# A change to a kernel

A Trainium2 kernel in raw Bass. Each change is traced through the code before it is run; then its result is given, and at the end why.

## The inputs

From the reference program:

~~~python
D_MODEL = 1024
BATCH = 1
SEQ = 512
DEPTH = 2
GRID_W = 64
CTX_LEN = 256
D_MIX = D_MODEL
BRANCH_W = D_MIX // 2
A_HEADS = 8
A_QK = BRANCH_W // (2 * A_HEADS)
A_V = 2 * A_QK
CONV_W = 3
C_HEADS = 8
C_HEAD_DIM = BRANCH_W // C_HEADS
NA_KH = 8
NA_KW = 16
D_GROUPS = 8
D_GROUP_W = BRANCH_W // D_GROUPS
Q_BLOCK = 128
ROPE_BASE = 10000.0
EPS = 1e-6
N_EVEN = (DEPTH + 1) // 2
N_ODD = DEPTH // 2
EVEN_IN = 8 * BRANCH_W
ODD_IN = 6 * BRANCH_W
N_MIXERS = 2
N_ATTN_LAYERS = (DEPTH + 1) // 2
N_SGU_LAYERS = DEPTH // 2
N_HEADS = 16
N_KV_HEADS = 4
HEAD_DIM = 64
Q_PER_KV = N_HEADS // N_KV_HEADS
WINDOW = 128
BLOCK = 128
Q_DIM = N_HEADS * HEAD_DIM
KV_DIM = N_KV_HEADS * HEAD_DIM
QKV_DIM = Q_DIM + 2 * KV_DIM
ALIBI_MAX_BIAS = 8.0
CHUNK = 128
SGU_HALF = 3 * D_MODEL
N_SGU_GROUPS = 8
SGU_GROUP_DIM = SGU_HALF // N_SGU_GROUPS
D_FF = 2816
CONV_WIDTH = 3
_drawn_inputs = setup_inputs
def setup_inputs(seed=0):
    out = dict(first_inputs(seed))
    for name, value in second_inputs(seed + 1).items():
        if name != "x":
            out[name + "_2"] = value
    return out
def setup_inputs(seed=0):
    import zlib
    import numpy as np
    out = dict(_drawn_inputs(seed))
    spreads = {}
    factors = {'lam_a': 8.0,
     'rpb_c': 6.061,
     'sgu_ln_g_2': 4.099,
     'sgu_ln_b_2': 8.0,
     'sgu_b_s_2': 2.931,
     'ffn_conv_b_2': 3.935}
    for name, (base, spread) in spreads.items():
        noise = np.random.default_rng([zlib.crc32(name.encode()), seed]).standard_normal(out[name].shape)
        drawn = base * np.exp(spread * noise) if base else spread * noise
        out[name] = __import__('jax').numpy.asarray(drawn.astype(out[name].dtype))
    for name, factor in factors.items():
        out[name] = (out[name] * factor).astype(out[name].dtype)
    return out
~~~

## The kernel

This version passes the check below. Parts that the changes do not touch are left out, as marked.

~~~python
import math
from contextlib import ExitStack
import numpy as np
import concourse.bass as bass
from concourse import mybir
from concourse.alu_op_type import AluOpType as ALU
ACT = mybir.ActivationFunctionType
AX = mybir.AxisListType.X
F32 = mybir.dt.float32
F32R = mybir.dt.float32r
ds = bass.ds
P = 128
D = 1024
KT = D // P
TX, TC = 512, 256
TA = TX + TC
WORK = 32768
RING = 3
A_HEADS, A_QK = 8, 32
# ... lines 20 to 26 left out
EPS = 1e-6
# ... lines 28 to 30 left out
def _params():
    at = 0
# ... lines 33 to 47 left out
FIRST, WIDTH_OF = {}, []
# ... lines 49 to 52 left out
def build_kernel(nc, dram, out):
    with ExitStack() as ctx:
# ... lines 55 to 61 left out
        whi = sb("whi", [P, RING, 2048])
        ring_at = (nc.sbuf_base + 31) // 32 * 32
        raw = sb("raw", [P, RING, 2048])
        wlo = nc.alloc_sbuf_tensor_at("wlo", [P, RING, 2048], F32, offset=ring_at)
        mats = sb("mats", [P, 4, P])
        ident, ones, blk, rot = (mats[:, i, :] for i in range(4))
        wave = sb("wave", [P, 2, 512])
# ... lines 69 to 73 left out
        root = sb("root", [P, 6])
# ... lines 75 to 77 left out
        eps = sb("eps", [P, 1])
        bq8 = sb("bq8", [P, 8])
        lam4 = sb("lam4", [P, 4])
# ... lines 81 to 84 left out
        hroot = nc.alloc_sbuf_tensor_at("hroot", [P, 4, 6, 2], F32, offset=temp_at + 4 * 1600)
# ... lines 86 to 91 left out
        stat = sb("stat", [P, 96])
        ps = ctx.enter_context(nc.psum_tensor("ps", [P, 8, 512], F32))
        def place(name, at, shape, dtype=F32):
            return nc.alloc_sbuf_tensor_at(name, [P, *shape], dtype, offset=work_at + 4 * at)
        def parts(name, at, shape):
            return place(name, at, shape, F32R)
        def par(name, i, n=1):
            return pc[:, ds(PARAMS[name][0] + i, n)]
        h1hi, h1lo = parts("h1hi", 0, [KT, TA]), parts("h1lo", 6144, [KT, TA])
        cx = place("ctx", 12288, [KT, TC])
        A0 = 14336
# ... lines 103 to 108 stand in the diff
        sgb = place("sgb", A0 + 17000, [TA])
        y1, y1c = place("y1", A0, [KT, TX]), place("y1c", A0 + 16384, [KT, TC])
        mod_w = [place("mod_w0", 0, [6, 2048]), place("mod_w1", A0, [6, 2048])]
# ... lines 112 to 118 stand in the diff
        oq, ok = place("oq", A0, [4, TX]), place("ok", A0 + 2048, [4, TA])
        ov = place("ov", A0 + 5120, [6, 512])
        ogn, ogd, oud, oot = (place(k, A0 + 8192 + i * 2048, [4, TX]) for i, k in enumerate(("ogn", "ogd", "oud", "oot")))
        o1hi, o1lo = parts("o1hi", 0, [KT, TX]), parts("o1lo", 4096, [KT, TX])
        dft = place("dft", 0, [2, 4, TX])
        four = place("four", 4096, [4, 1024])
        bias_t = [place(f"bias_t{i}", 10240 + i * 960, [15, 64]) for i in range(2)]
        h2hi, h2lo = parts("h2hi", 0, [KT, TX]), parts("h2lo", 4096, [KT, TX])
        y2, ywo = place("y2", 0, [KT, TX]), place("ywo", 8192, [KT, TX])
# ... lines 128 to 136 left out
        ESTK, OSTK, SSTK = ([(FIRST[k] + 1 + i) % RING for i in range(2)] for k in ("out0", "out1", "wo"))
        sq = [temp[:, i * TA:(i + 1) * TA] for i in range(2)]
        acc = temp[:, 2 * TA:3 * TA]
# ... lines 140 to 142 left out
        rx, rc, sums = ps[:, 7, :], ps[:, 6, TC:2 * TC], ps[:, 6, 48:54]
# ... lines 144 to 147 left out
        panel_done = sem("panel_done")
        params_in, consts_in, x_in, out_done = sem("params_in"), sem("consts_in"), sem("x_in"), sem("out_done")
# ... lines 150 to 155 left out
        NORM = {k: i for i, k in enumerate(NORMS)}
# ... lines 157 to 170 left out
        n_hi = {k: sem(f"{k}_hi") for k in NORMS if "pre" in k}
        n_ok = {k: sem(f"{k}_done") for k in NORMS}
        e_free, zed, cb_in, sg_in, b_free = (sem(n) for n in ("e_free", "z_made", "cb_copied",
                                                              "gate_b_made", "b_made"))
        rot_mm, rot_done = sem("rotated"), sem("rope_done")
# ... lines 176 to 183 stand in the diff
        o_free = sem("odd_free")
        fo = {k: sem(f"fourier_{k}") for k in ("const", "half", "copied", "full", "out")}
        y_free = {k: sem(f"{k}_free") for k in ("out0", "out1", "wo", "ffn0_out", "sgu_out", "ffn1_out")}
        v_free, kdup = sem("v_copied"), sem("k_doubled")
        alibi_ready, dist_in = sem("alibi_ready"), sem("dist_in")
        swa_even = sem("swa_even_heads")
        sa = {k: sem(f"swa_{k}") for k in ("scores", "negmax", "exp", "probs", "transposed",
                                           "copied", "pv", "out", "hi", "lo", "mixed")}
        ff = [{k: sem(f"ffn{i}_{k}") for k in ("scaled", "tap", "taps", "gelu", "gated")} for i in range(2)]
# ... lines 193 to 201 stand in the diff
            sp.dma_start(x[:], dram["xT"]).then_inc(x_in, 16)
            sp.dma_start(cx[:], dram["ctxT"]).then_inc(x_in, 16)
            sp.dma_start(mats[:], dram["mats"]).then_inc(params_in, 16)
            def load(phase, k, n):
                if n >= RING:
                    sp.wait_ge(panel_done, n - RING + 1)
                sp.dma_start(raw[:, n % RING, 0:WIDTH_OF[n]], dram[phase][k, :, :])\
# ... lines 209 to 218 left out
            sp.dma_start(wave[:], dram["wave"]).then_inc(consts_in, 16)
            sp.dma_start(small[:], dram["dft64"]).then_inc(consts_in, 16)
            sp.dma_start(mask64[:], dram["mask64"]).then_inc(consts_in, 16)
            for e in range(2, 16):
                load("even", e, e)
                if e in MOD1_AFTER:
                    m = MOD1_AFTER.index(e)
                    if m:
                        sp.wait_ge(mod_used, 12 + m)
                    sp.dma_start(mraw[:], dram["mod1"][m, :, :]).then_inc(mod1_in, 16)
            sp.wait_ge(mod_used, 24)
            sp.dma_start(wst[:], dram["wsT"]).then_inc(late_in, 16)
            sp.dma_start(bsb[:], dram["bs"]).then_inc(late_in, 16)
            for phase, count, width in PHASES[1:]:
                p0 = FIRST[phase]
# ... lines 234 to 240 stand in the diff
                        sp.wait_ge(sa["scores"], 16)
                    load(phase, k, n)
            for kt in range(KT):
                sp.wait_ge(n_ok["ffnpost1"], kt + 1)
                sp.dma_start(out[:, kt, :], x[:, kt, :]).then_inc(out_done, 16)
            sp.wait_ge(out_done, 16 * KT)
        @block.tensor
        def _(pe):
            def r(ap):
                return ap.bitcast(F32R)
# ... lines 251 to 262 left out
            def feature_panel(n, banks, cbank, hi, lo, kts=range(KT)):
# ... lines 264 to 269 left out
                last.then_inc(panel_done, 1)
            def paced_panel(n, banks, cbank, hi, lo, parts_made, kts=range(KT)):
# ... lines 272 to 281 left out
                last.then_inc(panel_done, 1)
            def paced_pair(n, hi, lo, parts_made):
                pe.wait_ge(split_done, n + 2)
                for kt in range(KT):
                    pe.wait_ge(parts_made, kt + 1)
                    for i in range(2):
                        for j in range(2):
                            last = x_part(n + i, 2 * i + j, j, kt, hi, lo, kt == 0, kt == KT - 1)
                        if kt == KT - 1:
                            last.then_inc(panel_done, 1)
# ... lines 292 to 327 left out
            def mod_columns(layer, k):
                pe.wait_ge(mod_rows, 12 * layer + k + 1)
                for j in range(2):
                    at = 64 * layer + 4 * k + 2 * j
# ... lines 332 to 346 left out
            def sums_added(key):
# ... lines 348 to 350 left out
                column_sums(sq[1], range(4), False, True).then_inc(n_mm, 1)
            def spread(key, tiles):
# ... lines 353 to 357 left out
            def ctx_sums(i):
# ... lines 359 to 361 left out
                column_sums(sq[1], range(4, 6), False, True).then_inc(c_mm, 1)
# ... lines 363 to 368 left out
            def transposed(o, in_):
                return pe.transpose(o, in_, ident)
# ... lines 371 to 381 left out
            def even_panel(e):
                s = e % 2
                if e in (4, 6, 8):
                    pe.wait_ge(e_free, e)
                elif e >= 10:
                    pe.wait_ge((zed, b_free)[s], (e - 8) // 2)
                elif e in (2, 3):
                    pe.wait_ge(e_free, e - 1)
                if e in (4, 5):
                    token_panel(e, 3 * s, 6, h1hi, h1lo)
                elif e == 0:
# ... lines 393 to 395 left out
            even_panel(0)
            even_panel(1)
            pe.wait_ge(mod_ready, 2)
            for k in range(8, 12):
# ... lines 400 to 411 stand in the diff
            def stacked_product(o, slot, q_at, width, k_at, n):
# ... lines 413 to 470 stand in the diff
                    last = pe.matmul(ps[:, 4, 16 * t + 2 * c:16 * t + 2 * c + 2], sq[t % 2][:, c * P:(c + 1) * P],
                                     blk[:, 0:P:64], start=True, stop=True)
                last.then_inc(ea["sums"], 1)
            for t in range(4):
                pe.wait_ge(ea["inverse"], t + 1)
                if t >= 2:
                    pe.wait_ge(ea["normed"], t - 1)
# ... lines 478 to 482 left out
                last.then_inc(ea["spread"], 1)
# ... lines 484 to 519 left out
            last.then_inc(panel_done, 1)
# ... lines 521 to 618 left out
            def swa_scores(u):
# ... lines 620 to 622 left out
                k0 = 0 if n else P
# ... lines 624 to 727 left out
        def _(act):
            order = [0, 0]
            def step(ins):
                order[1] += 1
                ins.then_inc(act_order, 1)
                act.wait_ge(act_order, order[0] + order[1])
            def tell(ins, done, value):
                ins.then_inc(done, 1)
                act.wait_ge(done, value)
            def copy(o, in_, func=ACT.Identity, **kw):
                return act.activation(o, in_, func, **kw)
# ... lines 739 to 753 left out
            def norm_root(key, tiles=range(4)):
                act.wait_ge(n_mm, 2 * NORM[key] + 1)
                tell(copy(root[:, tiles[0]:tiles[-1] + 1], sums[:, tiles[0]:tiles[-1] + 1], ACT.Sqrt, bias=eps[:, 0:1],
                          scale=1.0 / D), n_rt, 2 * NORM[key] + 1)
# ... lines 758 to 760 left out
            def hi_parts(key, hi, layer, ctx_too):
                for kt in range(KT):
                    full = sq[kt % 2]
# ... lines 764 to 767 left out
            def scaled_parts(key, after, gain):
                for kt in range(KT):
                    act.wait_ge(n_ok[after], kt + 1)
                    copy(h2hi[:, kt, :], x[:, kt, :], scale=gain(kt)).then_inc(n_hi[key], 1)
# ... lines 772 to 776 left out
            def mod_row(layer, k):
# ... lines 778 to 781 left out
                copy(rows[k % 2], mod_bank(layer, k)).then_inc(mod_rows, 1)
# ... lines 783 to 797 left out
            def features_out(n, s, o, co, func=ACT.Identity, scale=1.0):
                act.wait_ge(panel_done, n + 1)
                step(copy(co, ps[:, 4 + s, :].rearrange("p (j n) -> p j n", j=2), func, scale=scale))
                return copy(o, ps[:, 2 * s:2 * s + 2, :], func, scale=scale)
            for e in range(8):
                s = e % 2
                if e // 2 == 2:
                    act.wait_ge(panel_done, e + 1)
# ... lines 806 to 818 left out
            for j in range(4):
                e = 8 + 2 * j
                act.wait_ge(panel_done, e + 1)
                step(copy(eob[:, j, TX:TA], ps[:, 4, 0:TC]))
                tell(copy(eob[:, j, 0:TX], ps[:, 0, :]), cb_in, j + 1)
                mod_row(1, MOD1_AFTER.index(e))
                act.wait_ge(panel_done, e + 2)
                if j:
                    act.wait_ge(b_free, j)
# ... lines 828 to 899 stand in the diff
                    n, s = FIRST[phase] + k, k % 2
                    act.wait_ge(panel_done, n + 1)
                    for j in range(2):
                        kw = dict(bias=par(bias, 2 * k + j)) if bias else {}
                        square(norm, 2 * k + j, ps[:, 2 * s + j, :], **kw)
                    if bias:
                        step(copy(dst[:, 2 * k, 0:TX], ps[:, 2 * s, :], bias=par(bias, 2 * k)))
                        last = copy(dst[:, 2 * k + 1, 0:TX], ps[:, 2 * s + 1, :], bias=par(bias, 2 * k + 1))
# ... lines 908 to 911 left out
            for k in range(4):
                n, s = FIRST["out0"] + k, k % 2
                if k < 3:
                    act.wait_ge(panel_done, n + 1)
# ... lines 916 to 919 left out
                if k == 3:
                    copy(y1[:, 6:8, 0:TX], ps[:, 2:4, :]).then_inc(y_free["out0"], 1)
                    norm_root("post0")
                    act.wait_ge(panel_done, n + 1)
# ... lines 924 to 934 left out
            def odd_out(k):
                b, s = k // 2, k % 2
                act.wait_ge(panel_done, FIRST["odd"] + k + 1)
                if b == 3:
                    at = (2, 5)[s]
                    last = copy(ov[:, :, s * 256:(s + 1) * 256].rearrange("p (b t) n -> p b t n", t=2),
                                ps[:, at:at + 3, :].rearrange("p b (t n) -> p b t n", t=2))
                else:
                    at = ((0, 2), (4, 0), (2, 0), None, (0, 2), (4, 0))[b][s]
# ... lines 944 to 988 left out
            def odd_exp(u):
# ... lines 990 to 992 left out
                scr = ps[:, 2 * (u % 2):2 * (u % 2) + 2, :].rearrange("p b n -> p (b n)")
                act.activation(oprob[u % 4][:, :], scr[:, 0:TA], ACT.Exp, bias=stat[:, 8 + u % 4:9 + u % 4],
                               accum_out=stat[:, 16 + u % 4:17 + u % 4]).then_inc(oa["exp"], 1)
# ... lines 996 to 1022 left out
            for k in range(5):
                act.wait_ge(q_scaled, k + 1)
                dst = sq8[:, 2 * k:2 * k + 2, :] if k < 4 else sk2[:]
                for j in range(2):
                    ins = copy(dst[:, j, :], dst[:, j, :],
                               bias=bq8[:, 2 * k + j:2 * k + j + 1] if k < 4 else par("b_qkv", 8 + j),
                               scale=0.125 if k < 4 else 1.0)
# ... lines 1030 to 1034 left out
            def swa_exp(u):
                k0 = 0 if u % 4 else P
# ... lines 1037 to 1040 left out
                for q in range(4):
                    act.activation(
                        sprob[u % 4][:, q, k0:256],
                        ps[:, 2 * (u % 2) + q // 2, q % 2 * 256 + k0:q % 2 * 256 + 256], ACT.Exp,
                        bias=stat[:, 32 + o + q:33 + o + q], accum_out=stat[:, 48 + o + q:49 + o + q])\
                        .then_inc(sa["exp"], 1)
                copy(stat[:, 64 + o:68 + o], stat[:, 64 + o:68 + o], ACT.Exp).then_inc(sa["exp"], 1)
            def swa_copy(u):
# ... lines 1049 to 1051 left out
                k0 = 0 if u % 4 else 1
# ... lines 1053 to 1064 left out
            def swa_hi(g):
# ... lines 1066 to 1068 left out
                for half in range(2):
                    r0 = 64 * half
# ... lines 1071 to 1140 left out
        def _(dve):
            order = [0, 0]
            def step(ins):
                order[1] += 1
                ins.then_inc(dve_order, 1)
                dve.wait_ge(dve_order, order[0] + order[1])
            def tell(ins, done, value):
                ins.then_inc(done, 1)
                dve.wait_ge(done, value)
            def split_at(n):
                if n < N_PANELS:
                    slot, width = n % RING, WIDTH_OF[n]
# ... lines 1153 to 1175 left out
            def pre_norm(key, ctx_too, hi, lo, mul, shift):
                dve.wait_ge(n_mm, 2 * NORM[key] + 2)
                per = 2 if ctx_too else 1
                def low(kt):
                    full = sq[kt % 2]
# ... lines 1181 to 1187 left out
                for kt in range(KT):
                    full = sq[kt % 2]
# ... lines 1190 to 1216 left out
            def normed(key, y, kt, mul):
# ... lines 1218 to 1220 left out
            def post_norm(key, y, copied, mul):
                norm_inverse(key)
                dve.wait_ge(y_free[copied], KT if y is y2 else 4)
# ... lines 1224 to 1226 left out
            def post_then_scaled(post, y, copied, mul, pre, gain):
# ... lines 1228 to 1233 left out
                dve.wait_ge(y_free[copied], KT if y is y2 else 4)
# ... lines 1235 to 1251 left out
            def modulation(layer, a, b, count):
                cols = ps[:, 6, 64 * layer:64 * layer + 48].rearrange("p (k c) -> p k c", c=2)
# ... lines 1254 to 1265 left out
            input_scale(0)
            pre_norm("pre0", True, h1hi, h1lo, lambda kt, c: amul[:, kt, c:c + 1],
                     lambda kt, c: modc[0][:, kt, c:c + 1])
            for n in range(2, 4):
                split_at(n)
# ... lines 1271 to 1284 stand in the diff
                step(dve.tensor_scalar(ycv[:, 0:769], zpad[:, 1:770], cw[1], None, ALU.mult))
                for a in (0, 2):
                    step(dve.scalar_tensor_tensor(out=ycv[:, 0:769], in0=zpad[:, a:a + 769], scalar=cw[a],
                                                  in1=ycv[:, 0:769], op0=ALU.mult, op1=ALU.add))
                dve.wait_ge(sg_in, j + 1)
                step(dve.tensor_tensor(sgb[:, TX:TA], sgb[:, TX:TA], ps[:, 5, 0:TC], ALU.mult))
# ... lines 1291 to 1350 stand in the diff
                dve.tensor_copy(hwide[:, t, :, :].rearrange("p c (a n) -> p c a n", a=2),
                                hroot[:, t, :, :].unsqueeze(3).broadcast_to([P, 6, 2, 64])).then_inc(ea["inverse"], 1)
            for t in range(2, 4):
                split_tensor(h1hi, h1lo, np.s_[:, 4 + t, :], eob[:, t, :], ea["mixed"], t + 1)
            for t in range(4):
                dve.wait_ge(ea["spread"], t + 1)
# ... lines 1357 to 1360 left out
                split_tensor(h1hi, h1lo, np.s_[:, t, :], ega[:, t, :], ea["mixed"], t + 5)
# ... lines 1362 to 1396 left out
            dve.wait_ge(panel_done, FIRST["odd"] + 12)
            step(dve.memset(sq[0], 0.0))
            for s in range(2):
                other = 64 - 64 * s
                dve.tensor_copy(wlo[other:other + 64, OSTK[s], TA:2 * TA].bitcast(F32R), sq[0][other:other + 64, :])\
                    .then_inc(oa["zeroed"], 1)
            for f in range(4):
                dve.wait_ge(fo["full"], f + 1)
                tell(dve.tensor_tensor(ogd[:, f, :], ogd[:, f, :], ps[:, 4 + f, :], ALU.mult), fo["out"], f + 1)
            def odd_max(u):
# ... lines 1407 to 1413 left out
                scr = ps[:, b:b + 2, :].rearrange("p b n -> p (b n)")
# ... lines 1415 to 1429 left out
                split_tensor(o1hi, o1lo, np.s_[:, 4 + t, :], ogd[:, t, :], oa["mixed"], t + 1)
            for t in range(4):
                step(dve.tensor_tensor(oot[:, t, :], oot[:, t, :], ogn[:, t, :], ALU.mult))
                split_tensor(o1hi, o1lo, np.s_[:, t, :], oot[:, t, :], oa["mixed"], t + 5)
# ... lines 1434 to 1461 left out
            def swa_max(u):
                g, n = u // 4, u % 4
                k0 = 0 if n else P
                o = 4 * (u % 4)
                dve.wait_ge(sa["scores"], u + 1)
                scr = ps[:, 2 * (u % 2):2 * (u % 2) + 2, :].rearrange("p b (q n) -> p (b q) n", q=2)[:, :, k0:256]
# ... lines 1468 to 1477 left out
                    split_tensor(h2hi, h2lo, np.s_[:, t, :], so[:, t, :], sa["mixed"], t + 1)
            swa_max(0)
            swa_max(1)
            for u in range(16):
                if u + 2 < 16:
                    swa_max(u + 2)
                k0 = 0 if u % 4 else P
# ... lines 1485 to 1554 left out
            dve.wait_ge(sg["root"], 1)
# ... lines 1556 to 1563 left out
            def mix(k):
                s = k % 2
                for j in range(2):
# ... lines 1567 to 1574 left out
                    mixed = ps[:, 4 + 2 * s + j, :].rearrange("p (c n) -> p c n", c=4)
# ... lines 1576 to 1580 left out
            for k in range(12):
                split_at(p0 + k + 2)
                dve.wait_ge(panel_done, p0 + k + 1)
# ... lines 1584 to 1594 left out
        def _(pool):
            pool.wait_ge(late_in, 32)
            pool.affine_select(out=wst[:], in_=wst[:], compare_op=ALU.is_ge, fill=0.0, base=0,
                               pattern=[[0, SG_GROUPS], [1, P]], channel_multiplier=-1).then_inc(sg["ws"], 1)
            def lo_part(done, count, hi, full, out):
# ... lines 1600 to 1614 stand in the diff
                v = bias_t[h % 2][:]
                pool.tensor_tensor(v, v, mask64[:].unsqueeze(1).broadcast_to([P, 15, 64]), ALU.add)\
                    .then_inc(oa["bias"], 1)
                pool.wait_ge(oa["bias"], h + 1)
                a, s, t = h % 2 * 64, h % 2, h // 2
                pool.wait_ge(oa["hi"], 3 * (h + 1))
                lo_part(oa["lo"], 2 * h + 1, whi[a:a + 64, OSTK[s], 0:TX], oq[a:a + 64, t, :],
                        whi[64 - a:128 - a, OSTK[s], 0:TX])
                lo_part(oa["lo"], 2 * h + 2, wlo[a:a + 64, OSTK[s], 0:TA], ok[a:a + 64, t, :],
# ... lines 1624 to 1630 left out
            for g in range(KV_HEADS):
                s = g % 2
                pool.wait_ge(sa["hi"], 3 * (g + 1))
                for half in range(2):
                    r0, r1, cols = 64 * half, 64 - 64 * half, slice(half * 1024, half * 1024 + 1024)
# ... lines 1636 to 1638 left out
def _constants():
# ... lines 1640 to 1643 left out
    rot = np.zeros((P, P), f)
# ... lines 1645 to 1653 left out
    wave = np.stack([np.cos(ang.astype(np.float64)), np.sin(ang.astype(np.float64))], 1).astype(f)
# ... lines 1655 to 1662 left out
    scale = 1 / math.sqrt(TX * 64)
# ... lines 1664 to 1678 left out
def _panels(w, cols=256):
# ... lines 1680 to 1690 left out
def kernel(**inputs):
# ... lines 1692 to 1716 left out
    part = [w[:, i * 512:(i + 1) * 512] for i in range(8)]
# ... lines 1718 to 1739 left out
~~~

## The check

Each version is built for the chip and then run in the instruction-level simulator with its race detector on. The run must end, and the outputs must be finite and agree with the reference within bounds. A version can fail by a data race, a semaphore race, a deadlock, NaN or inf, wrong values, a read of memory that it has not written, or a refusal by the build. The simulator fills memory that was never written with NaN and refuses most reads of bytes that still belong to an earlier tile. The race detector takes semaphore waits and drains, with what follows from them, as order. Queue order serves between TensorE's matmuls and transposes, except in the row-tile case below; on another engine it does not order a compute instruction's write after an earlier compute instruction's read, whatever the distance. It also counts as data races, when nothing orders them, two engines on one PSUM bank and 32-partition quadrant, reads included; two matmuls from different row tiles of one tiling mode into one bank and quadrant; and two Pool instructions in which different Q7 cores both read or both write the same 16 partitions, the cores being counted from each operand's start partition. A wait on an engine's compute instruction covers its earlier compute instructions. Most reads of SBUF or PSUM bytes last written under another tensor's name are refused, padding included.

## Change 1, to the kernel above

~~~diff
--- before.py
+++ after.py
@@ -103,6 +103,7 @@
         eq, ek = place("eq", A0, [4, TA]), place("ek", A0 + 3072, [4, TA])
         ev = place("ev", A0 + 6144, [6, 512])
         hwide = place("hwide", A0, [4, 6, P])
+        eql, ekl = parts("eql", A0, [4, TA]), parts("ekl", A0 + 3072, [4, TA])
         ega, eob, eot = (place(k, A0 + 9216 + i * 3072, [4, TA]) for i, k in enumerate(("ega", "eob", "eot")))
         zpad = place("zpad", A0 + 15360, [776])
         ycv = place("ycv", A0 + 16200, [776])
@@ -112,7 +113,7 @@
         rows_t = place("rows", A0 + 17800, [512])
         rows = [rows_t[0:2, i * 256:(i + 1) * 256] for i in range(2)]
         atx = [place(f"atx{i}", i * 3072, [6, 512]) for i in range(2)]
-        atc = [place(f"atc{i}", 6144 + i * 512, [2, 256]) for i in range(2)]
+        ept = [place(f"ept{i}", i * 768, [6, P]) for i in range(4)]
         prob = [place(f"prob{i}", 7168 + i * 1536, [2, TA]) for i in range(3)]
         prob.append(temp[:, 0:2 * TA].rearrange("p (m n) -> p m n", m=2))
         oprob = [place(f"oprob{i}", 7168 + i * 768, [TA]) for i in range(4)]
@@ -176,8 +177,8 @@
         mod_in, mod1_in, mod_used, late_in = ([sem(f"mod_in{i}") for i in range(6)], sem("mod1_in"),
                                                 sem("mod_used"), sem("late_in"))
         ea = {k: sem(f"even_{k}") for k in ("scores", "negmax", "exp", "probs", "transposed",
-                                            "copied", "pv", "out", "zeroed", "hi", "lo", "sq", "sums", "root", "inverse", "spread",
-                                            "normed", "mixed", "lam", "lam_exp")}
+                                            "copied", "pv", "out", "hi", "lo", "sq", "sums", "var", "root",
+                                            "inverse", "spread", "normed", "mixed", "lam", "lam_exp")}
         oa = {k: sem(f"odd_{k}") for k in ("scores", "negmax", "exp", "probs", "transposed",
                                            "copied", "pv", "out", "zeroed", "hi", "lo", "bias_in", "bias", "mixed",
                                            "biased")}
@@ -193,9 +194,14 @@
         q_scaled, u_scaled = sem("qk_scaled"), sem("sgu_u_scaled")
         sg = {k: sem(f"sgu_{k}") for k in ("v", "moments", "root", "normed", "gelu", "gated",
                                            "rowsum", "ws", "rows_copied", "uhalf")}
+        EVEN_UNITS = [(hp, t, a) for hp in range(4) for t in range(6) for a in range(2)]
+        EVEN_MOVES = [2 if t < 4 else 1 for _, t, _ in EVEN_UNITS]
+        moved = [sum(EVEN_MOVES[:u]) for u in range(len(EVEN_UNITS) + 1)]
+        ROPE = [(side, j) for j in range(4) for side in range(2)]
         block = ctx.enter_context(nc.Block())
         def mod_bank(layer, k):
-            return ps[0:2, 5 if layer == 0 and k < 8 else 7, 0:256]
+            at = 256 * layer
+            return ps[0:2, 6 if layer else 5 if k < 8 else 7, at:at + 256]
         @block.sync
         def _(sp):
             sp.dma_start(pc[:], dram["params"]).then_inc(params_in, 16)
@@ -234,7 +240,7 @@
                 for k in range(count):
                     n = p0 + k
                     if (phase, k) == ("out0", 1):
-                        sp.wait_ge(ea["scores"], 96)
+                        sp.wait_ge(ea["scores"], 48)
                     elif (phase, k) == ("out1", 1):
                         sp.wait_ge(oa["scores"], 32)
                     elif (phase, k) == ("wo", 1):
@@ -400,12 +406,18 @@
                 mod_panel(0, k)
                 mod_columns(0, k)
             for e in range(2, 16):
+                if 4 <= e < 12:
+                    side, j = ROPE[e - 4]
+                    pe.wait_ge(e_free, 2 * side + j // 2 + 1)
+                    if e > 4:
+                        pe.wait_ge(rot_done, e - 4)
+                    pe.matmul(ps[:, 7, :], rot, (eq, ek)[side][:, j, 0:TX], start=True, stop=True).then_inc(rot_mm, 1)
                 even_panel(e)
                 if e in MOD1_AFTER:
                     m = MOD1_AFTER.index(e)
-                    if m == 1:
+                    if m == 0:
                         pe.wait_ge(mod_ready, 4)
-                    if m:
+                    else:
                         mod_columns(1, m - 1)
                     mod_panel(1, m)
             mod_columns(1, 11)
@@ -413,58 +425,68 @@
                 q = r(whi[:, slot, q_at:q_at + P])
                 pe.matmul(o, q, r(wlo[:, slot, k_at:k_at + n]), start=True, stop=False)
                 return pe.matmul(o, q, r(wlo[:, slot, width + k_at:width + k_at + n]), start=False, stop=True)
+            def even_scores(u):
+                hp, t, a = EVEN_UNITS[u]
+                b, slot, at = 3 * (u % 2), ESTK[hp // 2], hp % 2 * TA
+                if t == 0 and a == 0:
+                    pe.wait_ge(ea["lo"], 2 * (hp + 1))
+                if u >= 2:
+                    pe.wait_ge(ea["exp"], 2 * (u - 1))
+                def term(o, m, i, k0, n):
+                    rows = slice(64 * a + 32 * m, 64 * a + 32 * m + 32)
+                    q = (whi[rows, slot, at + t * P:at + t * P + P], eql[rows, hp, t * P:(t + 1) * P])[i == 2]
+                    k = (wlo[rows, slot, at + k0:at + k0 + n], ekl[rows, hp, k0:k0 + n])[i == 1]
+                    return pe.matmul(o, r(q), r(k), start=i == 0, stop=i == 2)
+                if t < 4:
+                    for i in range(3):
+                        term(ps[:, b + 1, 0:256], 0, i, 512, 256)
+                    for i in range(3):
+                        term(ps[:, b, :], 0, i, 0, 512)
+                        term(ps[:, b + 2, :], 1, i, 256, 512)
+                    for i in range(3):
+                        last = term(ps[:, b + 1, 256:512], 1, i, 0, 256)
+                else:
+                    for i in range(3):
+                        for m in range(2):
+                            last = term(ps[:, b + m, 0:256], m, i, 512, 256)
+                last.then_inc(ea["scores"], 1)
+            def even_pv(p, half):
+                hp, t, _ = EVEN_UNITS[2 * p]
+                kts = (range(3 * half, 3 * half + 3), range(4 + half, 5 + half))[t >= 4]
+                if half == 0:
+                    pe.wait_ge(ea["copied"], moved[2 * p + 2])
+                    if t == 4:
+                        pe.wait_ge(ea["out"], 2 * hp + 1)
+                    elif t == 0 and hp:
+                        pe.wait_ge(ea["out"], 2 * hp)
+                for kt in kts:
+                    for a in range(2):
+                        h = 2 * hp + a
+                        last = pe.matmul(ps[64 * a:64 * a + 64, 7, t % 4 * P:t % 4 * P + P], ev[:, kt, h * 64:h * 64 + 64],
+                                         ept[(2 * p + a) % 4][:, kt, :], start=kt == (0 if t < 4 else 4), stop=kt == 5)
+                if half:
+                    last.then_inc(ea["pv"], 1)
+            def even_transposes(u, kts, n):
+                if n:
+                    pe.wait_ge(ea["copied"], n)
+                for i, kt in enumerate(kts):
+                    at = kt * P if EVEN_UNITS[u][1] < 4 else (kt - 4) * P
+                    last = transposed(ps[:, 6, i * P:(i + 1) * P], prob[u % 4][:, 0, at:at + P])
+                last.then_inc(ea["transposed"], 1)
             pe.wait_ge(b_free, 4)
-            for t in range(8):
-                if t >= 2:
-                    pe.wait_ge(rot_done, t - 1)
-                src = (eq, ek)[t // 4]
-                pe.matmul(ps[:, t % 2, :], rot, src[:, t % 4, 0:TX], start=True, stop=True).then_inc(rot_mm, 1)
-            pe.wait_ge(rot_done, 8)
-            units = [(h, t) for h in range(A_HEADS) for t in range(6)]
-            def even_scores(v):
-                h, t = units[v // 2]
-                m, b = v % 2, 2 * (v % 2)
-                if v % 12 == 0:
-                    pe.wait_ge(ea["lo"], 3 * (h + 1))
-                if v >= 2:
-                    pe.wait_ge(ea["exp"], v - 1)
+            even_scores(0)
+            even_scores(1)
+            for u, (hp, t, a) in enumerate(EVEN_UNITS):
+                if u + 2 < len(EVEN_UNITS):
+                    even_scores(u + 2)
+                pe.wait_ge(ea["probs"], u + 1)
                 if t < 4:
-                    stacked_product(ps[:, b, :], ESTK[h % 2], m * TA + t * P, TA, 0, TX)
-                    last = stacked_product(ps[:, b + 1, 0:TC], ESTK[h % 2], m * TA + t * P, TA, TX, TC)
-                else:
-                    last = stacked_product(ps[:, b, 0:TC], ESTK[h % 2], m * TA + t * P, TA, TX, TC)
-                last.then_inc(ea["scores"], 1)
-            def even_pv(h, part):
-                if part == 0:
-                    pe.wait_ge(ea["copied"], 6 * h + 6)
-                    if h >= 1:
-                        pe.wait_ge(ea["out"], h)
-                if part < 3:
-                    for kt in range(2 * part, 2 * part + 2):
-                        pe.matmul(ps[0:64, 6, :], ev[:, kt, h * 64:h * 64 + 64], atx[h % 2][:, kt, :],
-                                  start=kt == 0, stop=kt == 5)
-                    return
-                for kt in range(2):
-                    last = pe.matmul(ps[0:64, 7, 0:TC], ev[:, 4 + kt, h * 64:h * 64 + 64], atc[h % 2][:, kt, :],
-                                     start=kt == 0, stop=kt == 1)
-                last.then_inc(ea["pv"], 1)
-            for v in range(6):
-                even_scores(v)
-            for u, (h, t) in enumerate(units):
-                if u + 3 < len(units):
-                    even_scores(2 * u + 6)
-                    even_scores(2 * u + 7)
-                pe.wait_ge(ea["probs"], u + 1)
-                if u >= 1:
-                    pe.wait_ge(ea["copied"], u)
-                for kt in range(6 if t < 4 else 2):
-                    last = transposed(ps[:, 4 + kt // 4, kt % 4 * P:kt % 4 * P + P],
-                                      prob[u % 4][:, 0, kt * P:(kt + 1) * P])
-                last.then_inc(ea["transposed"], 1)
-                if 1 <= t <= 4 and h:
-                    even_pv(h - 1, t - 1)
-            for part in range(4):
-                even_pv(A_HEADS - 1, part)
+                    even_transposes(u, range(4), moved[u])
+                if u >= 2:
+                    even_pv(u // 2 - 1, u % 2)
+                even_transposes(u, range(4, 6), moved[u] + (t < 4))
+            even_pv(len(EVEN_UNITS) // 2 - 1, 0)
+            even_pv(len(EVEN_UNITS) // 2 - 1, 1)
             for t in range(4):
                 pe.wait_ge(ea["sq"], t + 1)
                 for c in range(6):
@@ -828,72 +850,57 @@
                 step(copy(sgb[:, TX:TA], ps[:, 5, TC:2 * TC], ACT.Silu))
                 tell(copy(sgb[:, 0:TX], ps[:, 3, :], ACT.Silu), sg_in, j + 1)
                 mod_row(1, MOD1_AFTER.index(e + 1))
+            def even_hi(hp):
+                slot, at = ESTK[hp // 2], hp % 2 * TA
+                copy(whi[:, slot, at:at + TA].bitcast(F32R), eq[:, hp, :]).then_inc(ea["hi"], 1)
+                copy(wlo[:, slot, at:at + TA].bitcast(F32R), ek[:, hp, :]).then_inc(ea["hi"], 1)
+            act.wait_ge(panel_done, 16)
+            act.wait_ge(rot_done, 8)
+            even_hi(0)
             act.wait_ge(ea["lam"], 1)
             tell(copy(lam4[:, 0:2], lam4[:, 0:2], ACT.Exp), ea["lam_exp"], 1)
-            units = [(h, t) for h in range(A_HEADS) for t in range(6)]
-            def even_exp(v):
-                u, m = v // 2, v % 2
-                n = TA if units[u][1] < 4 else TC
-                act.wait_ge(ea["negmax"], v + 1)
+            def even_exp(u):
+                t, b = EVEN_UNITS[u][1], 3 * (u % 2)
+                act.wait_ge(ea["negmax"], u + 1)
                 if u >= 4:
-                    act.wait_ge(ea["transposed"], u - 3)
-                scr = ps[:, 2 * m:2 * m + 2, :].rearrange("p b n -> p (b n)")
-                act.activation(prob[u % 4][:, m, 0:n], scr[:, 0:n], ACT.Exp, bias=stat[:, v % 8:v % 8 + 1],
-                               accum_out=stat[:, 8 + v % 8:9 + v % 8]).then_inc(ea["exp"], 1)
+                    act.wait_ge(ea["transposed"], moved[u - 3])
+                flat = ps[:, b:b + 3, :].rearrange("p b n -> p (b n)")
+                for m in range(2):
+                    n = TA if t < 4 else TC
+                    at = m * (TA if t < 4 else 512)
+                    act.activation(prob[u % 4][:, m, 0:n], flat[:, at:at + n], ACT.Exp,
+                                   bias=stat[:, 2 * (u % 4) + m:2 * (u % 4) + m + 1],
+                                   accum_out=stat[:, 8 + u % 4:9 + u % 4] if m else stat[:, 32 + u:33 + u])\
+                        .then_inc(ea["exp"], 1)
             def even_copy(u):
-                h, t = units[u]
-                act.wait_ge(ea["transposed"], u + 1)
-                if h >= 2:
-                    act.wait_ge(ea["pv"], h - 1)
-                flat = ps[:, 4:6, :].rearrange("p b (k n) -> p (b k) n", n=P)
-                if t < 4:
-                    copy(atx[h % 2][:, :, t * P:(t + 1) * P], flat[:, 0:6, :]).then_inc(ea["copied"], 1)
-                else:
-                    copy(atc[h % 2][:, :, (t - 4) * P:(t - 3) * P], flat[:, 0:2, :]).then_inc(ea["copied"], 1)
-            def even_out(h):
-                act.wait_ge(ea["pv"], h + 1)
-                o = eot[h % 2 * 64:h % 2 * 64 + 64, h // 2, :]
-                step(copy(o[:, 0:TX], ps[0:64, 6, :]))
-                tell(copy(o[:, TX:TA], ps[0:64, 7, 0:TC]), ea["out"], h + 1)
-            def even_hi(h, part):
-                a, s, t = h % 2 * 64, h % 2, h // 2
-                if h >= 2:
-                    act.wait_ge(ea["scores"], 12 * (h - 1))
-                for m in range(2):
-                    if part == 0:
-                        r0 = a + 32 * m
-                        copy(whi[r0:r0 + 32, ESTK[s], m * TA:(m + 1) * TA].bitcast(F32R), eq[r0:r0 + 32, t, :])\
-                            .then_inc(ea["hi"], 1)
-                    else:
-                        r0 = 64 * m
-                        copy(wlo[r0:r0 + 64, ESTK[s], 0:TA].bitcast(F32R), ek[a:a + 64, t, :]).then_inc(ea["hi"], 1)
-            act.wait_ge(ea["zeroed"], 4)
-            act.wait_ge(rot_done, 8)
-            for h in range(2):
-                even_hi(h, 0)
-                even_hi(h, 1)
-            for v in range(4):
-                even_exp(v)
-            for u, (h, t) in enumerate(units):
-                if u + 2 < len(units):
-                    even_exp(2 * u + 4)
-                    even_exp(2 * u + 5)
-                if u:
-                    even_copy(u - 1)
-                if t >= 4 and h + 2 < A_HEADS:
-                    even_hi(h + 2, t - 4)
-                if t == 5 and h:
-                    even_out(h - 1)
-            even_copy(len(units) - 1)
-            even_out(A_HEADS - 1)
+                if u >= 4:
+                    act.wait_ge(ea["pv"], u // 2 - 1)
+                for i, kts in enumerate(((0, 4), (4, 6))[2 - EVEN_MOVES[u]:]):
+                    act.wait_ge(ea["transposed"], moved[u] + i + 1)
+                    copy(ept[u % 4][:, kts[0]:kts[1], :], ps[:, 6, 0:(kts[1] - kts[0]) * P]
+                         .rearrange("p (k n) -> p k n", n=P)).then_inc(ea["copied"], 1)
+            def even_out(hp, part):
+                act.wait_ge(ea["pv"], 6 * hp + (4, 6)[part])
+                cols = (slice(0, TX), slice(TX, TA))[part]
+                tell(copy(eot[:, hp, cols], ps[:, 7, 0:(TX, TC)[part]]), ea["out"], 2 * hp + part + 1)
+            even_exp(0)
+            for u, (hp, t, a) in enumerate(EVEN_UNITS):
+                if u + 1 < len(EVEN_UNITS):
+                    even_exp(u + 1)
+                even_copy(u)
+                if (t, a) == (1, 0) and hp < 3:
+                    even_hi(hp + 1)
+                if (t, a) == (0, 1) and hp:
+                    even_out(hp - 1, 1)
+                elif (t, a) == (4, 1):
+                    even_out(hp, 0)
+            even_out(3, 1)
             for t in range(4):
                 if t >= 2:
                     act.wait_ge(ea["sums"], t - 1)
                 copy(sq[t % 2], eot[:, t, :], ACT.Square).then_inc(ea["sq"], 1)
-            act.wait_ge(ea["sums"], 4)
-            tell(copy(hroot[:].rearrange("p t c a -> p t (c a)"),
-                      ps[:, 4, 0:64].rearrange("p (t n) -> p t n", n=16)[:, :, 0:12],
-                      ACT.Sqrt, bias=eps[:, 0:1], scale=1.0 / 64), ea["root"], 1)
+            act.wait_ge(ea["var"], 1)
+            tell(copy(hroot[:], hroot[:], ACT.Sqrt, scale=1.0 / 64), ea["root"], 1)
             def out_copy(phase, norm, dst, bias=None):
                 act.preload_act_table(ACT.Sqrt)
                 for k in range(4):
@@ -1271,14 +1278,28 @@
             dve.wait_ge(mod_cols, 12)
             modulation(0, 16, 24, 3)
             output_scale(0)
+            dve.wait_ge(consts_in, 48)
+            def rope(n):
+                side, j = ROPE[n]
+                src, tmp = (eq, ek)[side][:, j, 0:TX], acc[:, 0:TX]
+                dve.wait_ge(rot_mm, n + 1)
+                step(dve.tensor_tensor(tmp, ps[:, 7, :], wave[:, 1, :], ALU.mult))
+                step(dve.tensor_tensor(src, src, wave[:, 0, :], ALU.mult))
+                tell(dve.tensor_tensor(src, src, tmp, ALU.add), rot_done, n + 1)
             for n in range(4, 9):
+                if n >= 6:
+                    rope(n - 6)
                 split_at(n)
             step(dve.memset(zpad[:, 0:771], 0.0))
             for j in range(4):
+                if j < 3:
+                    rope(3 + 2 * j)
                 split_at(9 + 2 * j)
                 dve.wait_ge(cb_in, j + 1)
                 step(dve.tensor_tensor(zpad[:, 514:770], eob[:, j, TX:TA], ps[:, 4, TC:2 * TC], ALU.mult))
                 tell(dve.tensor_tensor(zpad[:, 1:513], eob[:, j, 0:TX], ps[:, 1, :], ALU.mult), zed, j + 1)
+                if j < 2:
+                    rope(4 + 2 * j)
                 if j < 3:
                     split_at(10 + 2 * j)
                 cw = [par("conv_b", 4 * tap_i + j) for tap_i in range(3)]
@@ -1291,60 +1312,59 @@
                 step(dve.tensor_tensor(sgb[:, 0:TX], sgb[:, 0:TX], ps[:, 2, :], ALU.mult))
                 step(dve.tensor_tensor(eob[:, j, TX:TA], sgb[:, TX:TA], ycv[:, 513:769], ALU.mult))
                 tell(dve.tensor_tensor(eob[:, j, 0:TX], sgb[:, 0:TX], ycv[:, 0:512], ALU.mult), b_free, j + 1)
+            def even_lo(hp):
+                slot, at = ESTK[hp // 2], hp % 2 * TA
+                for i, (lo, full, hi) in enumerate(((eql, eq, whi), (ekl, ek, wlo))):
+                    dve.wait_ge(ea["hi"], 2 * hp + i + 1)
+                    dve.tensor_tensor(lo[:, hp, :], full[:, hp, :], hi[:, slot, at:at + TA], ALU.subtract)\
+                        .then_inc(ea["lo"], 1)
+            even_lo(0)
             dve.wait_ge(mod_cols, 24)
             modulation(1, 0, 24, 5)
-            dve.wait_ge(panel_done, 16)
-            step(dve.memset(sq[0], 0.0))
-            for s in range(2):
-                dve.tensor_copy(whi[:, ESTK[s], 0:2 * TA].bitcast(F32R).rearrange("p (m n) -> p m n", m=2),
-                                sq[0].unsqueeze(1).broadcast_to([P, 2, TA])).then_inc(ea["zeroed"], 1)
-                other = 64 - 64 * s
-                dve.tensor_copy(wlo[other:other + 64, ESTK[s], TA:2 * TA].bitcast(F32R), sq[0][other:other + 64, :])\
-                    .then_inc(ea["zeroed"], 1)
-            dve.wait_ge(consts_in, 48)
-            for t in range(8):
-                src = (eq, ek)[t // 4][:, t % 4, 0:TX]
-                dve.wait_ge(rot_mm, t + 1)
-                tmp = sgb[:, 0:TX]
-                step(dve.tensor_tensor(tmp, ps[:, t % 2, :], wave[:, 1, :], ALU.mult))
-                step(dve.tensor_tensor(src, src, wave[:, 0, :], ALU.mult))
-                tell(dve.tensor_tensor(src, src, tmp, ALU.add), rot_done, t + 1)
             lamp = par("lam", 0, 128).rearrange("p (a b n) -> p a b n", a=2, b=2)
             step(dve.tensor_tensor(lam_t[:].rearrange("p (a n) -> p a n", a=2), lamp[:, :, 0, :], lamp[:, :, 1, :], ALU.mult))
             tell(dve.tensor_reduce(lam4[:, 0:2], lam_t[:].rearrange("p (a n) -> p a n", a=2), AX, ALU.add), ea["lam"], 1)
             dve.wait_ge(ea["lam_exp"], 1)
             step(dve.tensor_tensor(lam4[:, 2:3], lam4[:, 1:2], lam4[:, 0:1], ALU.subtract))
             step(dve.tensor_scalar(lam4[:, 3:4], lam4[:, 2:3], -LAM0, None, ALU.add))
-            units = [(h, t) for h in range(A_HEADS) for t in range(6)]
-            def even_max(v):
-                n = TA if units[v // 2][1] < 4 else TC
-                dve.wait_ge(ea["scores"], v + 1)
-                scr = ps[:, 2 * (v % 2):2 * (v % 2) + 2, :].rearrange("p b n -> p (b n)")
-                dve.tensor_reduce(stat[:, v % 8:v % 8 + 1], scr[:, 0:n], AX, ALU.max, negate=True)\
-                    .then_inc(ea["negmax"], 1)
-            for v in range(4):
-                even_max(v)
-            for u, (h, t) in enumerate(units):
-                if u + 2 < len(units):
-                    even_max(2 * u + 4)
-                    even_max(2 * u + 5)
+            def even_max(u):
+                b, o = 3 * (u % 2), 2 * (u % 4)
+                dve.wait_ge(ea["scores"], u + 1)
+                if EVEN_UNITS[u][1] < 4:
+                    scr = ps[:, b:b + 3, :].rearrange("p b n -> p (b n)").rearrange("p (m n) -> p m n", m=2)
+                else:
+                    scr = ps[:, b:b + 2, 0:TC]
+                dve.tensor_reduce(stat[:, o:o + 2], scr, AX, ALU.max, negate=True).then_inc(ea["negmax"], 1)
+            even_max(0)
+            even_max(1)
+            for u, (hp, t, a) in enumerate(EVEN_UNITS):
                 n = TA if t < 4 else TC
-                o = 2 * (u % 4)
+                i = u % 4
                 dve.wait_ge(ea["exp"], 2 * u + 2)
-                step(dve.reciprocal(stat[:, 16 + o:18 + o], stat[:, 8 + o:10 + o]))
-                step(dve.tensor_tensor(stat[:, 17 + o:18 + o], stat[:, 17 + o:18 + o], lam4[:, 3:4], ALU.mult))
-                p = prob[u % 4]
-                step(dve.tensor_scalar(p[:, 0, 0:n], p[:, 0, 0:n], stat[:, 16 + o:17 + o], None, ALU.mult))
-                tell(dve.scalar_tensor_tensor(out=p[:, 0, 0:n], in0=p[:, 1, 0:n], scalar=stat[:, 17 + o:18 + o],
-                                              in1=p[:, 0, 0:n], op0=ALU.mult, op1=ALU.add), ea["probs"], u + 1)
-                if (h, t) == (7, 1):
+                step(dve.reciprocal(stat[:, 12 + i:13 + i], stat[:, 8 + i:9 + i]))
+                step(dve.scalar_tensor_tensor(out=stat[:, 16 + i:17 + i], in0=stat[:, 32 + u:33 + u], scalar=lam4[:, 3:4],
+                                              in1=stat[:, 12 + i:13 + i], op0=ALU.mult, op1=ALU.mult))
+                p = prob[i]
+                dve.scalar_tensor_tensor(out=p[:, 0, 0:n], in0=p[:, 1, 0:n], scalar=stat[:, 16 + i:17 + i],
+                                         in1=p[:, 0, 0:n], op0=ALU.mult, op1=ALU.add).then_inc(ea["probs"], 1)
+                if u + 2 < len(EVEN_UNITS):
+                    even_max(u + 2)
+                if (t, a) == (2, 0) and hp < 3:
+                    even_lo(hp + 1)
+                if u == 40:
                     split_at(FIRST["out0"])
+            step(dve.scalar_tensor_tensor(out=stat[:, 32:80], in0=stat[:, 32:80], scalar=64 * EPS, in1=stat[:, 32:80],
+                                          op0=ALU.mult, op1=ALU.mult))
             dve.wait_ge(ea["out"], 8)
             for t in range(4):
                 step(dve.scalar_tensor_tensor(out=ega[:, t, :], in0=eot[:, t, :], scalar=subl[:, 0:1], in1=ega[:, t, :],
                                               op0=ALU.mult, op1=ALU.mult))
             for t in range(2):
                 split_tensor(h1hi, h1lo, np.s_[:, 4 + t, :], eob[:, t, :], ea["mixed"], t + 1)
+            dve.wait_ge(ea["sums"], 4)
+            tell(dve.tensor_tensor(hroot[:].rearrange("p t c a -> p t (c a)"),
+                                   ps[:, 4, 0:64].rearrange("p (t n) -> p t n", n=16)[:, :, 0:12],
+                                   stat[:, 32:80].rearrange("p (t n) -> p t n", n=12), ALU.add), ea["var"], 1)
             dve.wait_ge(ea["root"], 1)
             step(dve.reciprocal(hroot[:], hroot[:]))
             for t in range(4):
@@ -1600,15 +1620,6 @@
                 pool.tensor_tensor(out.bitcast(F32R), full, hi, ALU.subtract).then_inc(done, 1)
                 pool.wait_ge(done, count)
             pool.wait_ge(sg["ws"], 1)
-            for h in range(A_HEADS):
-                a, s, t = h % 2 * 64, h % 2, h // 2
-                pool.wait_ge(ea["hi"], 4 * (h + 1))
-                for m in range(2):
-                    r0, r1 = a + 32 * m, 64 - a + 32 * m
-                    lo_part(ea["lo"], 3 * h + m + 1, whi[r0:r0 + 32, ESTK[s], m * TA:(m + 1) * TA], eq[r0:r0 + 32, t, :],
-                            whi[r1:r1 + 32, ESTK[s], m * TA:(m + 1) * TA])
-                lo_part(ea["lo"], 3 * h + 3, wlo[a:a + 64, ESTK[s], 0:TA], ek[a:a + 64, t, :],
-                        wlo[a:a + 64, ESTK[s], TA:2 * TA])
             pool.wait_ge(consts_in, 48)
             for h in range(8):
                 pool.wait_ge(oa["bias_in"], 16 * (h + 1))
~~~

### Trace

1. Hunks in order.
 - Names: `eql`/`ekl` are laid over `eq`/`ek`; `ept` replaces `atc`, and `atx` in the even attention.
 - Semaphores: `zeroed` goes, `var` comes. `EVEN_UNITS` has 48 entries, `moved` counts copies, `ROPE` has 8 entries. Layer 1 mod rows move to bank 6, columns 256:512.
 - SP waits for `scores` 48.
 - PE: rotation goes to bank 7 among panels 4 to 11. Scores use K=32 products in banks 0-2 and 3-5, transposes bank 6, PV bank 7.
 - ACT: `even_hi`, `even_exp`, `even_copy`, `even_out`, and the square root in `hroot`.
 - DVE: `rope`, `even_lo`, maxima, one combining pass, and `var`.
 - Pool: the even lo parts go.

2. Aliasing. `eql` covers `eq`'s 3072 floats exactly. Does anything read `eq` after `eql` is written? `even_lo(hp)` waits `ea["hi"]` for 2hp+1 and 2hp+2, so ACT has read that tile. It writes only tile hp, while `even_hi(hp+1)` reads tile hp+1. PE reads `eql` after `ea["lo"]` 2(hp+1). The names stay consistent.

3. Removed zeroing. With `FIRST["out0"]` = 16 and three slots, ESTK is 2 and 0. Each pair writes all 128 partitions of 768 columns at 0 or 768, and `term` reads only those. Panels 14 and 15 have released the slots by `panel_done` 16. Raw slot 2 is reloaded only after `scores` 48, the last unit. No unwritten byte is read.

4. Rotation. At e=4, PE needs `e_free` 1 and no `rot_done`. At e=5 it needs `rot_done` 1, which DVE's `rope(0)` gives after `split_at(5)`. At e=9 it needs 5: `rope(4)` follows `cb_in` 1, which rests on panel 8, already issued. At e=10 it needs 6: `rope(5)` follows `sg_in` 1 and panel 9. At e=11 it needs 7: `rope(6)` follows `cb_in` 2 and panel 10. `rope(7)` waits `rot_mm` 8, issued at e=11. No cycle appears. `wave` is covered by `consts_in` 48, queued before panel 2. The bodies that raise `e_free`, and `split_at`'s wait, are left out.

5. Banks 6 and 7 before attention. Layer 0's bank 7 rows are read by ACT before `mod_columns(0, 11)`, which precedes the loop. In bank 6, `mod_panel(1,m)` follows `mod_ready` 4 at m=0, then `mod_columns(1,m-1)`, which waits `mod_rows` 12+m, so ACT has finished with the old row. `modulation(1,...)` waits `mod_cols` 24. Starting a group clears bits, not data. These accesses are ordered on the printed lines.

6. Score layout for t < 4, a=0, b=0. Map 0 fills bank 0 with keys 0:512 and bank 1 columns 0:256 with keys 512:768. Map 1 fills bank 1 columns 256:512 with keys 0:256 and bank 2 with keys 256:768. Flat offsets 0 and 768 match `even_exp` and `even_max`. The three terms are hi·hi, hi·lo and lo·hi. The values and start flags agree.

7. Are the writes into bank 1 ordered? `rows = slice(64 * a + 32 * m, 64 * a + 32 * m + 32)` gives partitions 0:32 for m=0 and 32:64 for m=1. The start partition and K=32 put these on row tiles 0 and 32. The first loop, `term(ps[:, b + 1, 0:256], 0, i, 512, 256)`, writes bank 1 in all four quadrants from row tile 0. The last, `term(ps[:, b + 1, 256:512], 1, i, 0, 256)`, writes the same bank and quadrants from row tile 32. Between them are six matmuls into banks 0 and 2, with no wait. The only semaphore is `last.then_inc(ea["scores"], 1)`, after the end.

8. Could the six products between serve as order? The Trainium skill's PSUM page says that different row tiles may not access one PSUM bank at the same time, and leaves that synchronisation to software; disjoint columns do not help. Its TensorE page reports matmuls starting and ending in program order, but also running concurrently across tiles about 4 ns apart. The check grants queue order on TensorE except between different row tiles of one tiling mode in one bank and quadrant, so distance supplies no edge. Row tile 0's products into bank 0 order nothing for row tile 32. Unit 0 already holds the unordered pair, and unit 1 repeats it in bank 4 on row tiles 64 and 96.

9. Across units: unit 2 returns to banks 0-2 after `ea["exp"]` 2, which covers both ACT reads and, through `negmax` and `scores`, unit 0's matmuls. For t >= 4, `b + m` separates the two row tiles by bank. The finding is confined to the middle bank for t < 4.

10. Transposes and copies. Unit 0 uses counts 0 and 1 and unit 1 counts 2 and 3. Unit 8 has one move of two blocks at count 16. Unit 47 is the last, at `moved[47]` = 79. Each bank 6 write waits for the preceding ACT read. `ept[u%4]` is rewritten after `pv` u//2-1, which includes the old pair. All of this is ordered.

11. PV. The two heads write partitions 0:64 and 64:128 of bank 7, disjoint quadrants, with full K. At unit 9 ACT waits `pv` 4 and raises `out` 1, which PE's t=4 pair awaits at unit 10. At unit 13 ACT raises `out` 2, which PE awaits at unit 14. The tail reaches `out` 8, as DVE expects.

12. Arithmetic. The combined row is s0·(P0 - lambda·P1), with P0 and P1 the normalised maps. The norm adds 64·EPS·s0² to the sum of squares and scales by 1/64, so s0 cancels. `stat[:, 32+u]` with u = 12hp+2t+a matches the `(t n)` view. `stat[8:12]` is rewritten only after `negmax` of unit u+4, later than the stepped reciprocal. Each DVE operation has at most one PSUM tensor. Nothing here gives wrong values.

13. Weighing. The one fault found is certain on every schedule: two K=32 row tiles write one bank and its quadrants inside `even_scores(0)`, with only queue order between. No earlier deadlock or unwritten read shows. The remaining doubt is whether the detector credits the intervening matmuls; the stated rule does not. The forecast is a data race in the middle score bank.

Verdict before the run: it fails with a data race (chance of passing: 30 in 100).

### Result

The version failed with a data race.

~~~text
PsumBankConflict: PSUM bank conflict (core 0): PE WRITE(ps) and the earlier PE WRITE(ps) both use PSUM bank 1, partitions 0-31, and nothing orders them: the earlier instruction is PE instruction #1937 and engine PE is only synchronized with PE instructions through #1932. PSUM collision: two Tensor Engine matmuls from different row tiles (stationary operands at SBUF partitions 0 and 32, tiling mode 32x128) write the same PSUM bank quadrant (partitions 0-127 and 0-127) without ordering. The PE array runs different row tiles of one tiling mode concurrently; on trn2 this is NRT error 1004 (PSUM_COLLISION) at 4 or more fp32 columns per matmul and silently wrong sums at 1-2 columns.
Prior Instruction I-2581 :  PE Matmult out=[dt.float32@ps_set+512:[[4096, 128], [1, 256]]] in=[dt.float32r@wlo_49_set+4608:[[6144, 32], [1, 256]], dt.float32r@eql_63_set:[[3072, 32], [1, 128]]] start_tensor_calc=False stop_tensor_calc=True tile_size=(32, 128) tile_position=(0, 0) 
Current Instruction I-2588 :  PE Matmult out=[dt.float32@ps_set+768:[[4096, 128], [1, 256]]] in=[dt.float32r@wlo_49_set+200704:[[6144, 32], [1, 256]], dt.float32r@whi_set+200704:[[6144, 32], [1, 128]]] start_tensor_calc=True stop_tensor_calc=False tile_size=(32, 128) tile_position=(32, 0) 
~~~

## Trying a fix

Step 7 found this fault: the message's bank 1 writes, `I-2581` at `tile_position=(0, 0)` and `I-2588` at `(32, 0)`, are its two loops in unit 0. A completion edge between them is needed; waiting after the six intervening products keeps the score layout.

~~~diff
--- before.py
+++ after.py
@@ -178,5 +178,5 @@
                                                 sem("mod_used"), sem("late_in"))
         ea = {k: sem(f"even_{k}") for k in ("scores", "negmax", "exp", "probs", "transposed",
-                                            "copied", "pv", "out", "hi", "lo", "sq", "sums", "var", "root",
+                                            "copied", "pv", "out", "hi", "lo", "sq", "sums", "var", "root", "mid",
                                             "inverse", "spread", "normed", "mixed", "lam", "lam_exp")}
         oa = {k: sem(f"odd_{k}") for k in ("scores", "negmax", "exp", "probs", "transposed",
@@ -440,8 +440,10 @@
                 if t < 4:
                     for i in range(3):
-                        term(ps[:, b + 1, 0:256], 0, i, 512, 256)
+                        shared = term(ps[:, b + 1, 0:256], 0, i, 512, 256)
+                    shared.then_inc(ea["mid"], 1)
                     for i in range(3):
                         term(ps[:, b, :], 0, i, 0, 512)
                         term(ps[:, b + 2, :], 1, i, 256, 512)
+                    pe.wait_ge(ea["mid"], 8 * hp + 2 * t + a + 1)
                     for i in range(3):
                         last = term(ps[:, b + 1, 256:512], 1, i, 0, 256)
~~~

The third product into the middle bank raises `mid`, and row tile 32 or 96 enters that bank only after the wait. Each head pair has eight units with t < 4, so the target `8 * hp + 2 * t + a + 1` rises by one per increment, 32 in all, and the increment always precedes its wait. One semaphore is added. A later fault, hidden because the run stopped at unit 0, is the main risk; the printed counts and aliases show none. Chance of passing: 77 in 100.

The patched version passed the check.

The run confirms that one edge from map 0's last product in the middle bank to map 1's first closes the reported conflict, and that this run met no second fault; the patched version was not run on a chip. The patch cures the fault, keeping layout and change. Waiting right after the first loop would also order them, but would hold back the products into the outer banks too.

## Why change 1 failed

The deciding rule is the check's own: queue order does not serve between TensorE matmuls from different row tiles of one tiling mode into one bank and quadrant. The replaced code used the full-height `stacked_product`, hence one row tile.

Overlap on a chip is a real hazard, but harm here is unclear. The Trainium skill's TensorE page measured in-order starts and ends, and three 512-column products of map 1's own row tile precede its first write to the shared bank.

The trace in hindsight. The verdict before the run was right. Step 7 decided it, by taking the row tiles from `rows` and noting that no wait stands between the two writes to bank 1. Step 8 correctly refused distance as an order, and step 9 correctly confined the fault to the middle bank for t < 4.

The patched version's pass settles, for the simulator, the doubts about rotation, aliasing, `moved` counts and the norm arithmetic. Step 4 left the `e_free` bodies and the wait in `split_at` open because those lines are not printed. Step 5 claimed too much in saying that its accesses are ordered on the printed lines: the body of `mod_panel` and the lines that raise `mod_ready` are left out as well.

To carry over. When TensorE products come to use different row tiles of one tiling mode, list the row tile, bank and quadrants of every matmul, and require an order by a completion wait, direct or through another engine, or by an explicit drain, wherever two row tiles of one mode meet in one bank and quadrant, even in disjoint columns with other matmuls between.
